# A change to a kernel

A Trainium2 kernel in Tile for eight cores. Each change is traced through the code before it is run; then its result is given, and at the end why.

## The inputs

From the reference program:

~~~python
D_MODEL = 1024
BATCH = 1
SEQ = 1024
DEPTH = 1
MIX_WIDTH = D_MODEL
GLA_WIDTH = MIX_WIDTH // 2
POOL_WIDTH = MIX_WIDTH - GLA_WIDTH
GLA_HEADS = 4
GLA_DV = GLA_WIDTH // GLA_HEADS
GLA_DK = GLA_DV // 2
GLA_KEY_WIDTH = GLA_HEADS * GLA_DK
GLA_GATE_RANK = 16
GLA_TAU = 16.0
GLA_CHUNK = 64
POOL_WINDOWS = (2, 4, 8, 16)
POOL_GROUPS = len(POOL_WINDOWS)
POOL_GROUP_WIDTH = POOL_WIDTH // POOL_GROUPS
PEER_HEADS = 8
PEER_NKEYS = 128
PEER_EXPERTS = PEER_NKEYS * PEER_NKEYS
PEER_QDIM = 256
PEER_HALF = PEER_QDIM // 2
PEER_TOPK = 16
PEER_TOKEN_BLOCK = 128
N_MOD = 6
EPS = 1e-6
IN_SIZES = (GLA_KEY_WIDTH, GLA_KEY_WIDTH, GLA_WIDTH, GLA_WIDTH, GLA_GATE_RANK, GLA_GATE_RANK, POOL_WIDTH)
IN_COLS = sum(IN_SIZES)
IN_SPLITS = tuple(int(s) for s in np.cumsum(IN_SIZES)[:-1])
kernel_name = "hybrid_gla_pool_peer_encoder_layer"
_drawn_inputs = setup_float32
def setup_float32(seed: int = 0) -> dict:
    key = jax.random.key(0)
    ks = jax.random.split(key, 24)
    L, D = DEPTH, D_MODEL
    f32 = jnp.float32
    def nrm(k, shape, scale):
        return jax.random.normal(k, shape, f32) * scale
    def gain(k, shape):
        return 1.0 + 0.01 * jax.random.normal(k, shape, f32)
    return {
        "x": jax.random.normal(ks[0], (BATCH, SEQ, D), f32),
        "c": jax.random.normal(ks[1], (BATCH, D), f32),
        "w_mod": nrm(ks[2], (L, D, N_MOD * D), 0.5 * D ** -0.5),
        "b_mod": nrm(ks[3], (L, N_MOD * D), 0.01),
        "g_pre_mix": gain(ks[4], (L, D)),
        "g_post_mix": gain(ks[5], (L, D)),
        "w_in": nrm(ks[6], (L, D, IN_COLS), D ** -0.5),
        "w_alpha_f": nrm(ks[7], (L, GLA_GATE_RANK, GLA_KEY_WIDTH), GLA_GATE_RANK ** -0.5),
        "b_alpha_f": nrm(ks[8], (L, GLA_KEY_WIDTH), 0.01),
        "w_alpha_b": nrm(ks[9], (L, GLA_GATE_RANK, GLA_KEY_WIDTH), GLA_GATE_RANK ** -0.5),
        "b_alpha_b": nrm(ks[10], (L, GLA_KEY_WIDTH), 0.01),
        "g_gla_head": gain(ks[11], (L, GLA_WIDTH)),
        "w_pool": nrm(ks[12], (L, POOL_GROUPS, POOL_GROUP_WIDTH, POOL_GROUP_WIDTH), POOL_GROUP_WIDTH ** -0.5),
        "pool_scale": gain(ks[13], (L, POOL_WIDTH)),
        "w_out": nrm(ks[14], (L, MIX_WIDTH, D), MIX_WIDTH ** -0.5),
        "g_pre_ffn": gain(ks[15], (L, D)),
        "g_post_ffn": gain(ks[16], (L, D)),
        "w_peer_q": nrm(ks[17], (L, D, PEER_HEADS * PEER_QDIM), D ** -0.5),
        "peer_sub_keys": nrm(ks[18], (L, PEER_HEADS, 2, PEER_NKEYS, PEER_HALF), PEER_HALF ** -0.5),
        "peer_u": nrm(ks[19], (L, PEER_EXPERTS, D), D ** -0.5),
        "peer_v": nrm(ks[20], (L, PEER_EXPERTS, D), PEER_HEADS ** -0.5),
    }
def setup_float32(seed=0):
    import zlib
    import numpy as np
    out = dict(_drawn_inputs(seed))
    spreads = {}
    factors = {'g_pre_mix': 2.835,
     'g_post_mix': 3.119,
     'b_alpha_f': 7.443,
     'b_alpha_b': 6.528,
     'g_gla_head': 4.303,
     'pool_scale': 3.539,
     'g_post_ffn': 8.0}
    for name, (base, spread) in spreads.items():
        noise = np.random.default_rng([zlib.crc32(name.encode()), seed]).standard_normal(out[name].shape)
        drawn = base * np.exp(spread * noise) if base else spread * noise
        out[name] = jnp.asarray(drawn.astype(out[name].dtype))
    for name, factor in factors.items():
        out[name] = (out[name] * factor).astype(out[name].dtype)
    return out
def setup_inputs():
    return {k: jnp.asarray(v).astype(jnp.bfloat16) for k, v in setup_float32(0).items()}
~~~

## The kernel

This version passes the check below. Parts that the changes do not touch are left out, as marked.

~~~python
import numpy as np
import concourse.bass as bass
from concourse import mybir
from concourse.kernels.custom_comms.mesh import (
    tile_mesh_allgather_device,
    tile_mesh_alltoall_device,
    tile_mesh_reducescatter_device,
)
A = mybir.AluOpType
AF = mybir.ActivationFunctionType
X = mybir.AxisListType.X
BF = mybir.dt.bfloat16
# ... lines 13 to 44 left out
    same = (j // 64) == (i // 64)
# ... lines 46 to 50 left out
def kernel(tc, ins, outs):
    nc = tc.nc
    V, S_, T, P, SY = nc.vector, nc.scalar, nc.tensor, nc.gpsimd, nc.sync
# ... lines 54 to 68 left out
    with tc.sbuf_pool(name="base", bufs=1) as bp, \
            tc.tile_pool(name="dram", bufs=1, space=bass.MemoryType.DRAM) as dp:
        gdr = dp.tile([16, 128], F32, name="gdr")
        zbr = dp.tile([192, 1], F32, name="zbr")
        scr = dp.tile([1, 1], F32, name="scr")
        ident = bp.tile([128, 128], F32, name="ident")
        identb = bp.tile([128, 128], BF, name="identb")
        onesf = bp.tile([128, 128], F32, name="onesf")
        UT = bp.tile([128, 8, 16, 128], BF, name="UT")
        vcol = bp.tile([128, 88], F32, name="vcol")
        mv = bp.tile([128, 48], F32, name="mv")
        xo = bp.tile([128, 1024], BF, name="xo")
        gs2 = bp.tile([128, 8], F32, name="gs2")
        gc = bp.tile([128, 16], F32, name="gc")
# ... lines 83 to 87 left out
        G2 = bp.tile([128, 1024], F32, name="G2")
        G1 = bp.tile([128, 1024], F32, name="G1")
# ... lines 90 to 96 left out
        P.affine_select(out=ident[:], in_=onesf[:], pattern=[[-1, 128]], compare_op=A.is_equal,
                        fill=0.0, base=0, channel_multiplier=1)
        V.tensor_copy(identb[:], ident[:])
        P.iota(iot[:], pattern=[[1, 128]], base=0, channel_multiplier=0)
        ps1_cm = tc.psum_pool(name="ps1", bufs=1)
        ps1 = ps1_cm.__enter__()
        pz_cm = tc.sbuf_pool(name="pz", bufs=1)
        pz = pz_cm.__enter__()
# ... lines 105 to 115 left out
        Wc = pz.tile([128, 8, 352], BF, name="Wc")
        wm2 = pz.tile([128, 4096], BF, name="wm2", tag="wm2")
        wAb = pz.tile([32, 128], BF, name="wAb")
        bab = pz.tile([128, 1], BF, name="bab")
        band = pz.tile([128, 5, 128], F32, name="band")
# ... lines 121 to 123 left out
        def vload(dst, names):
            r0 = 0
            for nm in names:
                n = ins[nm].shape[1] // 128
                SY.dma_start(out=dst[r0:r0 + n, :], in_=ins[nm][0, :].rearrange("(k p) -> k p", p=128))
                r0 += n
        xv = ins["x"][0].rearrange("(q e p) d -> p q e d", e=2, p=128)
        SY.dma_start(out=cT[:], in_=ins["c"][0, :].unsqueeze(1))
        SY.dma_start(out=wm1[:], in_=ins["w_mod"][0][:, 0:2048])
        SY.dma_start(out=xn[0][:], in_=xv[:, 0])
        SY.dma_start(out=Wc[:, :, 320:352], in_=win[:, :, 1536:1568])
        vload(vra, ("g_pre_mix", "b_mod"))
        SY.dma_start(out=wAb[0:16, 0:64], in_=ins["w_alpha_f"][0][:, bass.ds(hd * 64, 64)])
        SY.dma_start(out=wAb[16:32, 64:128], in_=ins["w_alpha_b"][0][:, bass.ds(hd * 64, 64)])
# ... lines 138 to 141 left out
        S_.activation(cth[:], c32[:], AF.Tanh)
        V.scalar_tensor_tensor(c32[:], cth[:], 1.0, c32[:], A.add, A.mult)
        V.tensor_copy(chl[:, 0:1], c32[:])
        V.tensor_tensor(chl[:, 1:2], c32[:], chl[:, 0:1], A.subtract)
        modp = pz.tile([128, 48], F32, name="modp")
        mg1 = pz.tile([128, 8, 16], F32, name="mg1")
        mg2 = bp.tile([128, 8, 32], F32, name="mg2")
        def mod_part(wmt, o, n, dst):
            mps = ps1.tile([128, 512], F32, name="mps", tag="zn", bufs=2)
            for j in range(n):
                T.matmul(mps[:, 2 * j:2 * j + 2], wmt[:, j * 128:(j + 1) * 128], chl[:], start=True, stop=True)
            V.tensor_reduce(modp[:, o:o + n], mps[:, 0:2 * n].rearrange("p (j t) -> p j t", t=2), X, A.add)
            tile_mesh_allgather_device(tc, dst[:], modp[:, o:o + n], "R p f -> S p R f", replica_groups=RG, stream=nxt())
        def mod_sum(src, o, n):
            V.tensor_reduce(mv[:, o:o + n], src[:].rearrange("p R f -> p f R"), X, A.add)
            V.tensor_tensor(mv[:, o:o + n], mv[:, o:o + n], vcol[:, 8 + o:8 + o + n], A.add)
        mod_part(wm1, 0, 16, mg1)
        SY.dma_start(out=scr[:], in_=modp[0:1, 0:1])
        xT = pz.tile([128, 8, 1024], BF, name="xT", tag="xT")
        ssx = pz.tile([128, 8], F32, name="ssx")
        junk = pz.tile([128, 1024], BF, name="junk", tag="jk")
        def x_tile(i, before=None):
            tp = ps1.tile([128, 1024], BF, name="tp", tag="tp", bufs=2)
            xi = xn[i // 2][:, i % 2, :]
            for k in range(8):
                T.transpose(tp[:, k * 128:(k + 1) * 128], xi[:, k * 128:(k + 1) * 128], identb[:])
            S_.activation(junk[:], xi, AF.Square, accum_out=ssx[:, i:i + 1])
            if before:
                before()
            V.tensor_copy(xT[:, :, i * 128:(i + 1) * 128], tp[:].rearrange("p (k t) -> p k t", k=8))
        SY.dma_start(out=xn[1][:], in_=xv[:, 1])
        SY.dma_start(out=xn[2][:], in_=xv[:, 2])
        SY.dma_start(out=xn[3][:], in_=xv[:, 3])
        SY.dma_start(out=Wc[:, :, 0:64], in_=win[:, :, bass.ds(hd * 64, 64)])
        SY.dma_start(out=Wc[:, :, 64:128], in_=win[:, :, bass.ds(hd * 64 + 256, 64)])
        SY.dma_start(out=Wc[:, :, 128:192], in_=win[:, :, bass.ds(pid * 64 + 512, 64)])
        SY.dma_start(out=Wc[:, :, 192:256], in_=win[:, :, bass.ds(pid * 64 + 1024, 64)])
        SY.dma_start(out=Wc[:, :, 256:320], in_=win[:, :, bass.ds(pid * 64 + 1568, 64)])
        SY.dma_start(out=bab[0:64, :], in_=ins["b_alpha_f"][0, bass.ds(hd * 64, 64)].unsqueeze(1))
        SY.dma_start(out=bab[64:128, :], in_=ins["b_alpha_b"][0, bass.ds(hd * 64, 64)].unsqueeze(1))
        SY.dma_start(out=glac[:], in_=glac_d[:, :])
        vload(vrb, ("g_post_mix", "g_pre_ffn", "g_post_ffn", "g_gla_head", "pool_scale"))
        SY.dma_start(out=wm2[:], in_=ins["w_mod"][0][:, 2048:6144])
        SY.dma_start(out=band[:], in_=bands_d[bass.ds(hd, 1), :, :, :].rearrange("o p a b -> (o p) a b"))
        SY.dma_start(out=xo[:], in_=ins["x"][0, bass.ds(pid * 128, 128), :])
        gsc = pz.tile([128, 8], F32, name="gsc")
# ... lines 188 to 190 left out
        W2 = pz.tile([128, 8, 2, 320], BF, name="W2")
        wA4 = pz.tile([128, 128], BF, name="wA4")
        wA = pz.tile([32, 128], F32, name="wA")
        aHL = pz.tile([128, 1024], BF, name="aHL", tag="waT")
        rstdN = pz.tile([128, 8], F32, name="rstdN")
        rbc = pz.tile([128, 1024], F32, name="rbc")
        u = [ps1.tile([64, 512], F32, name=f"u{hf}", tag=f"A{hf}", bufs=1) for hf in range(2)]
        g = [None, None]
        def u_mm(hf):
            for k in range(8):
                T.matmul(u[hf][:], Wa[:, k].rearrange("p a b -> p (a b)"), xT[:, k, hf * 512:(hf + 1) * 512],
                         start=k == 0, stop=k == 7)
        def a_hi(hf):
            S_.activation(aHL[0:64, hf * 512:(hf + 1) * 512], u[hf][:], AF.Copy)
        def a_lo(hf):
            sl = slice(hf * 512, (hf + 1) * 512)
            V.tensor_tensor(aHL[64:128, sl], u[hf][:], aHL[0:64, sl], A.subtract)
        def g_mm(hf):
            g[hf] = ps1.tile([128, 512], F32, name="g", tag="tp", bufs=2)
            T.matmul(g[hf][:], wA4[:], aHL[:, hf * 512:(hf + 1) * 512], start=True, stop=True)
        def rstd_x(hf):
            c = slice(hf * 4, hf * 4 + 4)
            V.tensor_scalar(rstdN[:, c], ssx[:, c], 1.0 / 1024, EPS, A.mult, A.add)
            P.tensor_tensor(rstdN[:, c], rstdN[:, c], nh[:, c], A.pow)
        def rb_mm(hf):
            rb = ps1.tile([128, 512], F32, name="rb", tag="zn", bufs=2)
            for i in range(4):
                T.matmul(rb[:, i * 128:(i + 1) * 128], rstdN[:, hf * 4 + i:hf * 4 + i + 1].to_broadcast([128, 128]), ident[:],
                         start=True, stop=True)
            S_.activation(rbc[:, hf * 512:(hf + 1) * 512], rb[:], AF.Copy)
        x_tile(0)
        x_tile(1)
        vps = ps1.tile([128, 1024], BF, name="vps", tag="tp", bufs=2)
        T.transpose(vps[:, 0:56], vra[:], identb[0:56, 0:56])
        V.tensor_copy(vcol[:, 0:56], vps[:, 0:56])
        wps = ps1.tile([128, 512], F32, name="wps", tag="zn", bufs=2)
        for _ in range(5):
            T.matmul(wps[:], identb[:], xT[:, 0:4, 0:128], start=True, stop=True)
# ... lines 229 to 231 left out
        mod_sum(mg1, 0, 16)
        V.scalar_tensor_tensor(gsc[:], mv[:, 8:16], 1.0, vcol[:, 0:8], A.add, A.mult)
        V.tensor_tensor(Waf[:], Wc[:, :, 320:352], gsc[:].unsqueeze(2).to_broadcast([128, 8, 32]), A.mult)
        V.tensor_copy(Wa[:, :, 0, :], Waf[:])
        V.tensor_tensor(Wa[:, :, 1, :], Waf[:], Wa[:, :, 0, :], A.subtract)
        x_tile(2)
        x_tile(3, before=lambda: rstd_x(0))
        V.tensor_copy(shl[:, :, 0], mv[:, 0:8])
        V.tensor_tensor(shl[:, :, 1], mv[:, 0:8], shl[:, :, 0], A.subtract)
        x_tile(4)
        x_tile(5)
        u_mm(0)
        x_tile(6)
        x_tile(7, before=lambda: rstd_x(1))
        a_hi(0)
        a_lo(0)
        rb_mm(0)
        u_mm(1)
        for k in range(8):
            if k < 4:
                P.tensor_scalar(W2[:, k, 0, 0:128], Wc[:, k, 0:128], gsc[:, k:k + 1], None, A.mult)
            else:
                S_.activation(W2[:, k, 0, 0:128], Wc[:, k, 0:128], AF.Copy, scale=gsc[:, k:k + 1])
            V.scalar_tensor_tensor(W2[:, k, 1, 0:128], Wc[:, k, 0:128], gsc[:, k:k + 1], W2[:, k, 0, 0:128], A.mult, A.subtract)
        a_hi(1)
        a_lo(1)
        rb_mm(1)
        g_mm(0)
        warm = pz.tile([128, 1], F32, name="warm")
        S_.activation(warm[:], nh[:, 0:1], AF.Softplus)
        zs_ = ps1.tile([128, 512], F32, name="zs_", tag="zn", bufs=2)
        for o, p, c0, c1 in ((0, 32, 320, 352), (2, 128, 0, 128), (4, 128, 128, 256), (6, 64, 256, 320)):
            for k in range(8):
                T.matmul(zs_[0:p, o:o + 2], Wc[:, k, c0:c1], shl[:, k, :], start=k == 0, stop=k == 7)
        za = pz.tile([32, 1], F32, name="za")
        zqd = pz.tile([128, 1], F32, name="zqd")
        zkd = pz.tile([128, 1], F32, name="zkd")
        zvd = pz.tile([128, 2], F32, name="zvd")
        ZB = pz.tile([128, 192], F32, name="ZB")
        V.tensor_reduce(za[:], zs_[0:32, 0:2], X, A.add)
        for o in (0, 64):
            V.tensor_reduce(zqd[o:o + 64, :], zs_[0:64, 2:4], X, A.add)
            V.tensor_reduce(zkd[o:o + 64, :], zs_[64:128, 2:4], X, A.add)
        V.tensor_reduce(zvd[:, 0:1], zs_[:, 4:6], X, A.add)
        V.tensor_reduce(zvd[0:64, 1:2], zs_[0:64, 6:8], X, A.add)
        SY.dma_start(out=zbr[0:128, :], in_=zvd[:, 0:1])
        SY.dma_start(out=zbr[128:192, :], in_=zvd[0:64, 1:2])
        SY.dma_start(out=ZB[:], in_=zbr[:, :].rearrange("a b -> b a").to_broadcast([128, 192]))
        g_mm(1)
        nba = pz.tile([128, 1], F32, name="nba")
        pa_cm.__exit__(None, None, None)
        pw_cm = tc.sbuf_pool(name="pw", bufs=1, side="right", reuse_waits="tile")
        pw = pw_cm.__enter__()
        wout = pw.tile([128, 8, 1024], BF, name="wout")
        wpool = pw.tile([128, 4, 128], BF, name="wpool")
        skT = pw.tile([128, 16, 128], BF, name="skT")
        sk = pw.tile([128, 16, 128], BF, name="sk")
        uv = ins["peer_u"][0].rearrange("(j p) d -> p j d", p=128)
        us = [pw.tile([128, 2, 1024], BF, name=f"us{n}") for n in range(4)]
        def u_load(j2):
            SY.dma_start(out=us[j2][:], in_=uv[:, 2 * j2:2 * j2 + 2, :])
        for j2 in range(4):
            u_load(j2)
        SY.dma_start(out=wpool[:], in_=ins["w_pool"][0].rearrange("g c d -> c g d"))
        SY.dma_start(out=sk[:], in_=ins["peer_sub_keys"][0].rearrange("h s n d -> n (h s) d"))
        for q in range(2):
            SY.dma_start(out=wout[:, 4 * q:4 * q + 4, :],
                         in_=ins["w_out"][0].rearrange("(k p) n -> p k n", p=128)[:, 4 * q:4 * q + 4, :])
        units = [16, 17] + list(range(16))
        turn = [0]
        def u_units(n, eng=None):
            for _ in range(n):
                if not units:
                    return
                j = units.pop(0)
                tp = ps1.tile([128, 1024], BF, name="tp", tag="tp", bufs=2)
                src = us[j // 2][:, j % 2, :] if j < 16 else sk[:, (j - 16) * 8:(j - 16) * 8 + 8, :].rearrange("p a b -> p (a b)")
                for k in range(8):
                    T.transpose(tp[:, k * 128:(k + 1) * 128], src[:, k * 128:(k + 1) * 128], identb[:])
                dst = UT[:, :, j, :] if j < 16 else skT[:, (j - 16) * 8:(j - 16) * 8 + 8, :]
                turn[0] += 1
                if eng == "A" or (eng is None and turn[0] % 2):
                    S_.activation(dst, tp[:].rearrange("p (k t) -> p k t", k=8), AF.Copy)
                else:
                    V.tensor_copy(dst, tp[:].rearrange("p (k t) -> p k t", k=8))
        zu = ps1.tile([128, 512], F32, name="zu", tag="zn", bufs=2)
        T.matmul(zu[:, 0:1], wA[:], za[:], start=True, stop=True)
        V.scalar_tensor_tensor(nba[:], zu[:, 0:1], -1.0, bab[:], A.mult, A.subtract)
        sp = pz.tile([128, 1024], F32, name="sp", tag="g1")
# ... lines 321 to 326 stand in the diff
            S_.activation(sp[:, sl], sp[:, sl], AF.Softplus, scale=-1.0, bias=nba[:, 0:1])
        qk = ps1.tile([128, 1024], F32, name="qk", tag="B", bufs=1)
        def qk_mm(hf, hl, ks=range(8)):
            for k in ks:
                T.matmul(qk[:, hf * 512:(hf + 1) * 512], W2[:, k, hl, 0:128], xT[:, k, hf * 512:(hf + 1) * 512],
# ... lines 332 to 413 stand in the diff
            for i in range(4):
                sl = slice((hf * 4 + i) * 128, (hf * 4 + i + 1) * 128)
                T.matmul(sf[:, i, :], k2[0:64, sl], q2[0:64, sl], start=True, stop=True)
                T.matmul(sb[:, i, :], k2[64:128, sl], q2[64:128, sl], start=True, stop=True)
# ... lines 418 to 468 stand in the diff
        def band_mm(i, m, src, last=False):
            prods = ((0, 0), (0, 1), (1, 0)) if m in (0, 2) else ((0, 0), (0, 1))
            for n, (bh, zh) in enumerate(prods):
                T.matmul(pp[:, i, :], bandb[:, bh, m, :], pzb[:, zh, src, :], start=first[0],
                         stop=last and n == len(prods) - 1)
                first[0] = False
        for i in range(8):
            band_mm(i, 0 if i == 0 else (2 if i == 7 else 1), i)
            if i > 0:
                band_mm(i, 3, i - 1, last=i == 7)
            if i < 7:
# ... lines 480 to 487 stand in the diff
                rows = slice(64 if n == 0 else 0, 64 if n == 15 else 128)
                T.matmul(O[e * 64:e * 64 + 64, i, :], q2[rows, n * 64:n * 64 + 64],
                         Sx[rows, n + 1:n + 1 + 1024 - 15:16], start=False, stop=i == 7)
        S_.activation(osq, O[:], AF.Square)
# ... lines 492 to 497 stand in the diff
        wq = p2.tile([128, 8, 2048], BF, name="wq")
        us += [p2.tile([128, 2, 1024], BF, name=f"us{n}") for n in range(4, 8)]
        wqv = ins["w_peer_q"][0].rearrange("(k p) n -> p k n", p=128)
        SY.dma_start(out=wq[:, 0:1, :], in_=wqv[:, 0:1, :])
        for j2 in range(4, 8):
            u_load(j2)
        for k in range(1, 8):
            SY.dma_start(out=wq[:, k:k + 1, :], in_=wqv[:, k:k + 1, :])
        mh = p2.tile([128, 8, 128], BF, name="mh")
        ml = p2.tile([128, 8, 128], BF, name="ml")
        ph = p2.tile([128, 4, 128], BF, name="ph")
        pl = p2.tile([128, 4, 128], BF, name="pl")
        junk = p2.tile([128, 1024], BF, name="junk2")
        hp = p2.tile([128, 2, 512], F32, name="hp")
        def split(dst, src, scales):
            for f in range(4):
                if f < 2:
                    S_.activation(hp[:, dst, f * 128:(f + 1) * 128], src[0][:, f, :], AF.Copy,
                                  scale=vcol[:, scales + f:scales + f + 1])
                else:
                    V.tensor_scalar(hp[:, dst, f * 128:(f + 1) * 128], src[1][:, f - 2, :],
                                    vcol[:, scales + f:scales + f + 1], None, A.mult)
            d = mh[:, dst * 4:dst * 4 + 4, :].rearrange("p a b -> p (a b)")
            V.tensor_copy(d, hp[:, dst, :])
            V.tensor_tensor(ml[:, dst * 4:dst * 4 + 4, :].rearrange("p a b -> p (a b)"), hp[:, dst, :], d, A.subtract)
        tpl = ps1.tile([128, 4, 128], F32, name="tpl", tag="tp", bufs=2)
        for f in range(4):
            T.transpose(tpl[:, f, :], rcvP[:, 2 * f:2 * f + 2, :].rearrange("p a b -> p (a b)"), ident[:])
        S_.activation(ph[:], tpl[:], AF.Copy)
        V.tensor_tensor(pl[:], tpl[:], ph[:], A.subtract)
        yt = [ps1.tile([128, 2, 128], F32, name="yt", tag="zn", bufs=2) for _ in range(2)]
        for g in range(4):
            T.matmul(yt[g // 2][:, g % 2, :], wpool[:, g, :], ph[:, g, :], start=True, stop=False)
            T.matmul(yt[g // 2][:, g % 2, :], wpool[:, g, :], pl[:, g, :], start=False, stop=True)
        split(1, yt, 84)
        del yt
        u_units(1, "A")
        mx = [ps1.tile([128, 512], F32, name=f"mx{hf}", tag=f"A{hf}", bufs=1) for hf in range(2)]
        def mix(fs, hf, start, stop):
            for hl in range(2):
                for f in fs:
                    T.matmul(mx[hf][:], (mh, ml)[hl][:, f, :], wout[:, f, hf * 512:(hf + 1) * 512],
                             start=start and f == fs[0] and hl == 0, stop=stop and f == fs[-1] and hl == 1)
        mix((4, 5, 6, 7), 0, True, False)
        rsh = p2.tile([128, 4], F32, name="rsh")
        rv = rcvG[:].rearrange("p (h e) f -> p h e f", e=2)
        onN = p2.tile([128, 4, 2, 64], F32, name="onN")
        V.tensor_tensor(rsh[:], rv[:, :, 0, 64], rv[:, :, 1, 64], A.add)
        V.tensor_scalar(rsh[:], rsh[:], 1.0 / 128, EPS, A.mult, A.add)
        P.tensor_tensor(rsh[:], rsh[:], nh[:, 0:4], A.pow)
        V.tensor_tensor(onN[:], rv[:, :, :, 0:64], rsh[:].unsqueeze(2).unsqueeze(3).to_broadcast([128, 4, 2, 64]), A.mult)
        ton = [ps1.tile([128, 2, 128], F32, name="ton", tag="zn", bufs=2) for _ in range(2)]
        for f in range(4):
            T.transpose(ton[f // 2][:, f % 2, :], onN[:, f, :, :].rearrange("p a b -> p (a b)"), ident[:])
        mix((4, 5, 6, 7), 1, True, False)
        split(0, ton, 80)
        del ton
        sm = p2.tile([128, 8], F32, name="sm")
        def rstd(dst, a):
            V.tensor_tensor(dst, sm[:, a:a + 1], sm[:, a + 1:a + 2], A.add)
            V.tensor_scalar(dst, dst, 1.0 / 1024, EPS, A.mult, A.add)
            P.tensor_tensor(dst, dst, nh[:, 0:1], A.pow)
        mg = p2.tile([128, 1024], F32, name="mg")
        for hf in range(2):
            sl = slice(hf * 512, (hf + 1) * 512)
            mix((0, 1, 2, 3), hf, False, True)
            S_.activation(junk[:, sl], mx[hf][:], AF.Square, accum_out=sm[:, hf:hf + 1])
            if hf:
                rstd(sm[:, 2:3], 0)
            V.tensor_tensor(mg[:, sl], mx[hf][:], G1[:, sl], A.mult)
        u_units(2, "A")
        for hf in range(2):
            sl = slice(hf * 512, (hf + 1) * 512)
            V.scalar_tensor_tensor(x1[:, sl], mg[:, sl], sm[:, 2:3], xo[:, sl], A.mult, A.add)
            S_.activation(junk[:, sl], x1[:, sl], AF.Square, accum_out=sm[:, 4 + hf:5 + hf])
        u_units(1, "V")
        rstd(sm[:, 6:7], 4)
        u_units(3, "A")
        h2n = p2.tile([128, 1024], F32, name="h2n")
        h2lo = p2.tile([128, 8, 128], BF, name="h2lo")
        h2f = p2.tile([128, 8, 128], F32, name="h2f")
        th2s = []
        for hf in range(2):
            V.tensor_scalar(h2n[:, hf * 512:(hf + 1) * 512], x1[:, hf * 512:(hf + 1) * 512], sm[:, 6:7], None, A.mult)
            th2 = ps1.tile([128, 4, 128], F32, name="th2", tag="zn", bufs=2)
            for i in range(4):
                T.transpose(th2[:, i, :], h2n[:, (hf * 4 + i) * 128:(hf * 4 + i + 1) * 128], ident[:])
            th2s.append(th2)
            for i in range(4):
                k = hf * 4 + i
                if hf == 0:
                    S_.activation(h2hi[:, k, :], th2[:, i, :], AF.Identity, scale=gs2[:, k:k + 1], bias=mv[:, 24 + k:25 + k])
                else:
                    V.tensor_scalar(h2hi[:, k, :], th2[:, i, :], gs2[:, k:k + 1], mv[:, 24 + k:25 + k], A.mult, A.add)
        tile_mesh_allgather_device(tc, h2a[:].rearrange("p k (R t) -> p k R t", R=8), h2hi[:],
                                   "R p k t -> S p k R t", replica_groups=RG, stream=nxt())
        for hf in range(2):
            for i in range(4):
                k = hf * 4 + i
                if hf == 0:
                    S_.activation(h2f[:, k, :], th2s[hf][:, i, :], AF.Identity, scale=gs2[:, k:k + 1], bias=mv[:, 24 + k:25 + k])
                else:
                    V.tensor_scalar(h2f[:, k, :], th2s[hf][:, i, :], gs2[:, k:k + 1], mv[:, 24 + k:25 + k], A.mult, A.add)
        del th2s, th2
        V.tensor_tensor(h2lo[:], h2f[:], h2hi[:], A.subtract)
        dbg("x1", x1[:]); dbg("h2hi", h2hi[:]); dbg("h2lo", h2lo[:])
        u_units(2, "A")
# ... lines 605 to 607 left out
        def s_mm(g):
            qh, ql = qhl[g]
            spn = ps1.tile([128, 4, 128], F32, name="spn", tag="tp", bufs=2)
# ... lines 611 to 613 left out
            V.scalar_tensor_tensor(sP[:, g * 4:g * 4 + 4, :], spn[:].bitcast(I32), -128,
                                   iot[:, None, :].to_broadcast([128, 4, 128]), A.bitwise_and, A.bitwise_or)
# ... lines 616 to 620 left out
        for g in range(4):
            qp = ps1.tile([128, 4, 128], F32, name="qp", tag="zn", bufs=2)
            for m in range(4):
                for hl, k in [(0, k) for k in range(8)] + ([(1, k) for k in range(8)] if g else []):
                    T.matmul(qp[:, m, :], wq[:, k, (g * 4 + m) * 128:(g * 4 + m + 1) * 128],
                             (h2hi, h2lo)[hl][:, k, :], start=k + hl == 0 and (g > 0 or m == 0), stop=k + hl == 8)
                if g and m == 1:
                    s_mm(g - 1)
                elif g and m % 2 == 0:
                    u_units(1, "A")
# ... lines 631 to 636 left out
            S_.activation(qh[:], qp[:], AF.Copy)
            V.tensor_tensor(ql[:], qp[:], qh[:], A.subtract)
            qhl[g] = (qh, ql)
        u_units(32, "A")
# ... lines 641 to 645 left out
        with tc.sbuf_pool(name="p3", bufs=1, reuse_waits="tile") as p3, tc.psum_pool(name="ps3", bufs=1, reuse_waits="tile") as ps3, \
# ... lines 647 to 657 left out
            def a_blocks(n):
                for _ in range(n):
# ... lines 660 to 666 left out
                    S_.activation(Ag[:, hf * 4:hf * 4 + 4, j, :], pa_[:], AF.Gelu)
            a_blocks(8)
            with tc.sbuf_pool(name="pt", bufs=1, reuse_waits="tile") as pt:
# ... lines 670 to 677 left out
                for dst, src in ((cand, vv), (code, ixf)):
                    o = 0
                    for a, n in ((0, 16), (1, 8), (2, 5), (3, 4), (4, 3), (5, 2), (6, 2), (7, 2)):
                        V.tensor_tensor(dst[:, :, o:o + n], src[:, :, 1, 0:n],
                                        src[:, :, 0, a:a + 1].to_broadcast([128, 8, n]), A.add)
                        o += n
                    V.tensor_tensor(dst[:, :, 42:50], src[:, :, 0, 8:16], src[:, :, 1, 0:1].to_broadcast([128, 8, 8]), A.add)
                c8 = pt.tile([128, 8, 16], F32, name="c8")
                ct = pt.tile([128, 8, 50], F32, name="ct")
                def top16(dst, src):
                    for h in range(8):
                        V.max(dst[:, h, 0:8], src[:, h, :])
                        V.match_replace(ct[:, h, :], dst[:, h, 0:8], src[:, h, :], -3.0e38)
                        V.max(dst[:, h, 8:16], ct[:, h, :])
                pos = pt.tile([128, 50], F32, name="pos")
                posk = pt.tile([128, 50], F32, name="posk")
                P.iota(pos[:], pattern=[[-1, 50]], base=63, channel_multiplier=0, allow_small_or_imprecise_dtypes=True)
                V.tensor_scalar(posk[:], pos[:], 16384.0, None, A.mult)
                V.tensor_tensor(code[:], code[:], posk[:, None, :].to_broadcast([128, 8, 50]), A.add)
# ... lines 697 to 699 left out
                V.tensor_tensor(ex[:], cand[:], c1[:].to_broadcast([128, 8, 50]), A.subtract)
                S_.activation(ex[:], ex[:], AF.Exp)
# ... lines 702 to 704 left out
                V.tensor_tensor(msk[:], cand[:], c8[:, :, 15:16].to_broadcast([128, 8, 50]), A.is_ge)
                V.tensor_tensor(code[:], code[:], msk[:], A.mult)
                V.scalar_tensor_tensor(ex[:], ex[:], 0.5, pos[:, None, :].to_broadcast([128, 8, 50]), A.mult, A.add)
# ... lines 708 to 723 left out
                V.tensor_tensor(kg[:], kg[:], pf[:], A.subtract)
                zs = pt.tile([128, 8], F32, name="zs")
                V.tensor_reduce(zs[:], kg[:], X, A.add)
                V.reciprocal(zs[:], zs[:])
                V.tensor_tensor(i12[:, 2, :].rearrange("p (a b) -> p a b", b=16), kg[:],
                                zs[:].unsqueeze(2).to_broadcast([128, 8, 16]), A.mult)
# ... lines 730 to 738 left out
            with tc.sbuf_pool(name="pe", bufs=1, reuse_waits="tile") as pe:
                Gr = [pe.tile([128, 8, 16, 32], BF, name=f"Gr{n}") for n in range(NP)]
                def c_mul(pn, hf, jh):
                    sel = (slice(None), slice(hf * 4, hf * 4 + 4), slice(jh * 8, jh * 8 + 8))
                    a = Ag[sel + (slice(pn * 32, pn * 32 + 32),)]
                    V.tensor_tensor(a, a, Gr[pn][sel], A.mult)
                with tc.sbuf_pool(name="pg", bufs=1, reuse_waits="tile") as pg:
                    io3 = pg.tile([128, 128, CH], BF, name="io3")
                    P.iota(io3[:], pattern=[[1, 128], [0, CH]], base=0, channel_multiplier=0,
                           allow_small_or_imprecise_dtypes=True)
                    for pn in range(NP):
# ... lines 750 to 753 left out
                        for q in range(32 // CH):
# ... lines 755 to 758 left out
                            V.tensor_tensor(E1[:], io3[:], i1T[:, None, t0:t0 + CH].to_broadcast(bsh), A.is_equal)
                            V.tensor_tensor(E2[:], io3[:], i2T[:, None, t0:t0 + CH].to_broadcast(bsh), A.is_equal)
                            V.tensor_tensor(E2[:], E2[:], gT[:, None, t0:t0 + CH].to_broadcast(bsh), A.mult)
                            for b in range(CH // 4):
# ... lines 763 to 770 left out
                                S_.activation(Gs[:].rearrange("p s j t -> p (s j) t")[:, :, tt:tt + 4],
                                              gq[:].rearrange("p t e -> p e t"), AF.Copy)
# ... lines 773 to 782 left out
                with tc.sbuf_pool(name="py", bufs=1, reuse_waits="tile") as py:
                    ob = py.tile([128, 1024], BF, name="ob")
                    sm2 = py.tile([128, 4], F32, name="sm2")
                    jk = py.tile([128, 1024], BF, name="jk")
# ... lines 787 to 797 left out
                    for t in range(16):
                        SY.dma_start(out=G2t[t * 4:t * 4 + 4, :], in_=gdr[8:16, :].rearrange("(a e) d -> a (e d)", e=2))
# ... lines 800 to 808 left out
                    def b_piece(c, q, after=None, then=None):
# ... lines 810 to 814 left out
                        for a in range(nd):
# ... lines 816 to 821 left out
                            S_.activation(Y[:, :, a, :] if c < 3 else Yt[:, :, :, a], ypv, AF.Copy)
# ... lines 823 to 826 left out
                    def tree(c, q):
# ... lines 828 to 831 left out
                        V.tensor_tensor(r4[:, :, 0:w], f[:, 0:4], f[:, 4:8], A.add)
                        V.tensor_tensor(r4[:, 0:2, 0:w], r4[:, 0:2, 0:w], r4[:, 2:4, 0:w], A.add)
                        V.tensor_tensor(rb[:, 0:w], r4[:, 0, 0:w], r4[:, 1, 0:w], A.add)
# ... lines 835 to 850 left out
                    def finish(c):
                        t0, n = CHK[c]
                        ts = slice(t0, t0 + n)
                        for dq in range(2):
                            sl = slice(dq * 512, (dq + 1) * 512)
                            S_.activation(jk[ts, sl], y2[dq][ts], AF.Square, accum_out=sm2[ts, dq:dq + 1])
                            V.tensor_tensor(yg[ts, sl], y2[dq][ts], G2[ts, sl], A.mult)
                        V.tensor_tensor(sm2[ts, 2:3], sm2[ts, 0:1], sm2[ts, 1:2], A.add)
                        S_.activation(sm2[ts, 3:4], sm2[ts, 2:3], AF.Sqrt, scale=1.0 / 1024, bias=epst[ts, 0:1])
                        V.reciprocal(sm2[ts, 3:4], sm2[ts, 3:4])
                        V.scalar_tensor_tensor(ob[ts], yg[ts], sm2[ts, 3:4], x1[ts], A.mult, A.add)
                    def send(c):
                        t0, n = CHK[c]
                        ts = slice(t0, t0 + n)
# ... lines 865 to 868 left out
                    S_.activation(sm2[:, 0:1], epst[:], AF.Sqrt)
# ... lines 870 to 887 left out
                    S_.activation(jk[0:64, 0:256], y3[0:64], AF.Square, accum_out=sm2[0:64, 3:4])
                    T.matmul(sq[:], blk[:], sm2[0:64, 3:4], start=True, stop=True)
                    V.tensor_tensor(ygt[:], y3[0:64], G2t[:], A.mult)
                    S_.activation(sm2[0:64, 2:3], sq[:], AF.Sqrt, bias=epst[0:64, 0:1])
                    ot = py.tile([64, 8, 256], BF, name="ot")
                    with tc.collective(replica_groups=RG, shared_outs=[ot[:]], sems=1, stream=nxt()) as cc:
                        (recv,) = cc.sems
                        V.reciprocal(sm2[0:64, 2:3], sm2[0:64, 2:3])
                        V.scalar_tensor_tensor(obt[:], ygt[:], sm2[0:64, 2:3], x1t[:], A.mult, A.add)
# ... lines 897 to 899 left out
~~~

## The check

Each version is built for the chip and then run in the instruction-level simulator with its race detector on. The run must end, and the outputs must be finite and agree with the reference within bounds. A version can fail by a data race, a semaphore race, a deadlock, NaN or inf, wrong values, a read of memory that it has not written, or a refusal by the build. The simulator fills memory that was never written with NaN and refuses most reads of bytes that still belong to an earlier tile. Tile gives a tile its slot at its first write; tiles of one tag take their slots in the order in which the code first writes them, while other ready work may be reordered; a deadlock over slots is found when the kernel is built. The race detector takes semaphore waits and drains, with what follows from them, as order. Queue order serves between TensorE's matmuls and transposes, except in the row-tile case below; on another engine it does not order a compute instruction's write after an earlier compute instruction's read, whatever the distance. It also counts as data races, when nothing orders them, two engines on one PSUM bank and 32-partition quadrant, reads included; two matmuls from different row tiles of one tiling mode into one bank and quadrant; and two Pool instructions in which different Q7 cores both read or both write the same 16 partitions, the cores being counted from each operand's start partition. A wait on an engine's compute instruction covers its earlier compute instructions. Most reads of SBUF or PSUM bytes last written under another tensor's name are refused, padding included.

## Change 1, to the kernel above

~~~diff
--- before.py
+++ after.py
@@ -321,6 +321,14 @@
         Bc = pz.tile([128, 1024], F32, name="Bc", tag="Bc")
         eb = pz.tile([128, 1032], F32, name="eb", tag="g2")
         enb = pz.tile([128, 1024], F32, name="enb", tag="g3")
+        w2t = pz.tile([128, 2, 192], F32, name="w2t", tag="jk")
+        def w2_hi(ks):
+            for k in ks:
+                S_.activation(W2[:, k, 0, 128:320], Wc[:, k, 128:320], AF.Copy, scale=gsc[:, k:k + 1])
+                if k < 6:
+                    P.tensor_scalar(w2t[:, k % 2, :], Wc[:, k, 128:320], gsc[:, k:k + 1], None, A.mult)
+                    P.tensor_tensor(W2[:, k, 1, 128:320], w2t[:, k % 2, :], W2[:, k, 0, 128:320], A.subtract)
+        w2_hi(range(3))
         for hf in range(2):
             sl = slice(hf * 512, (hf + 1) * 512)
             V.tensor_tensor(sp[:, sl], g[hf][:], rbc[:, sl], A.mult)
@@ -332,82 +340,97 @@
                          start=k + hl == 0, stop=k + hl == 8)
         qk_mm(0, 0)
         qk_mm(0, 1)
-        for k in range(8):
-            S_.activation(W2[:, k, 0, 128:320], Wc[:, k, 128:320], AF.Copy, scale=gsc[:, k:k + 1])
+        w2_hi(range(3, 8))
         for hf in range(2):
             sl = slice(hf * 512, (hf + 1) * 512)
             V.tensor_tensor_scan(Bc[0:64, sl], glac[0:64, 256:768], sp[0:64, sl], 0.0, A.mult, A.add)
             V.tensor_tensor_scan(Bc[64:128, sl][:, ::-1], glac[64:128, 256:768], sp[64:128, sl][:, ::-1], 0.0, A.mult, A.add)
-            if hf == 0:
-                mod_part(wm2, 16, 32, mg2)
-        for k in range(8):
+        for k in range(6, 8):
             V.scalar_tensor_tensor(W2[:, k, 1, 128:320], Wc[:, k, 128:320], gsc[:, k:k + 1], W2[:, k, 0, 128:320],
                                    A.mult, A.subtract)
+        mod_part(wm2, 16, 32, mg2)
         S_.activation(eb[:, 0:1024], Bc[:], AF.Exp, scale=-1.0 / 16)
         S_.activation(enb[:], Bc[:], AF.Exp, scale=1.0 / 16)
         vpb = ps1.tile([128, 1024], BF, name="vpb", tag="tp", bufs=2)
         T.transpose(vpb[:, 0:32], vrb[:], identb[0:32, 0:32])
         qk_mm(1, 0)
         qk_mm(1, 1)
-        zN = pz.tile([128, 8, 192], F32, name="zN")
-        def z_tile(i):
-            zn = ps1.tile([128, 512], F32, name="zn", tag="zn", bufs=2)
-            for k in range(8):
-                for hl in range(2):
-                    T.matmul(zn[:, 0:192], xT[:, k, i * 128:(i + 1) * 128], W2[:, k, hl, 128:320],
-                             start=k + hl == 0, stop=k + hl == 8)
-            if i < 6:
-                S_.activation(zN[:, i, :], zn[:, 0:192], AF.Copy, scale=rstdN[:, i:i + 1])
-                P.tensor_tensor(zN[:, i, :], zN[:, i, :], ZB[:], A.add)
-            else:
-                V.scalar_tensor_tensor(zN[:, i, :], zn[:, 0:192], rstdN[:, i:i + 1], ZB[:], A.mult, A.add)
         q2 = pz.tile([128, 1024], F32, name="q2")
         k2 = pz.tile([128, 1024], F32, name="k2")
         gam = pz.tile([128, 16], F32, name="gam")
         gz = pz.tile([128, 16], F32, name="gz")
-        for dst, o in ((k2, 64), (q2, 0)):
-            for hf in range(2):
-                sl = slice(hf * 512, (hf + 1) * 512)
-                V.tensor_tensor(dst[o:o + 64, sl], qk[o:o + 64, sl], rbc[o:o + 64, sl], A.mult)
-        z_tile(0)
-        S_.activation(k2[0:64, :], k2[64:128, :], AF.Copy)
-        z_tile(1)
-        S_.activation(q2[64:128, :], q2[0:64, :], AF.Copy)
-        z_tile(2)
-        ebv = eb[:, 0:1024].rearrange("p (n c) -> p n c", c=64)
-        V.tensor_copy(gam[0:64, :], ebv[0:64, :, 63])
-        V.tensor_copy(gam[64:128, :], ebv[64:128, :, 0])
-        V.tensor_copy(gz[:], gam[:])
-        V.memset(gz[0:64, 0:1], 0.0)
-        V.memset(gz[64:128, 15:16], 0.0)
-        V.scalar_tensor_tensor(k2[:], k2[:], zkd[:, 0:1], enb[:], A.add, A.mult)
-        ke = pz.tile([128, 1024], F32, name="ke", tag="g1")
-        V.tensor_tensor(ke[:].rearrange("p (n c) -> p n c", c=64), k2[:].rearrange("p (n c) -> p n c", c=64),
-                        gam[:].unsqueeze(2).to_broadcast([128, 16, 64]), A.mult)
-        V.scalar_tensor_tensor(q2[:], q2[:], zqd[:, 0:1], eb[:, 0:1024], A.add, A.mult)
+        gz3 = pz.tile([128, 64, 16], F32, name="gz3", tag="g1")
+        for hf in range(2):
+            sl = slice(hf * 512, (hf + 1) * 512)
+            V.tensor_tensor(k2[64:128, sl], qk[64:128, sl], rbc[64:128, sl], A.mult)
+            V.tensor_tensor(q2[0:64, sl], qk[0:64, sl], rbc[0:64, sl], A.mult)
+            S_.activation(k2[0:64, sl], k2[64:128, sl], AF.Copy)
+            S_.activation(q2[64:128, sl], q2[0:64, sl], AF.Copy)
+            if hf == 0:
+                ebv = eb[:, 0:1024].rearrange("p (n c) -> p n c", c=64)
+                V.tensor_copy(gam[0:64, :], ebv[0:64, :, 63])
+                V.tensor_copy(gam[64:128, :], ebv[64:128, :, 0])
+                V.tensor_copy(gz[:], gam[:])
+                V.memset(gz[0:64, 0:1], 0.0)
+                V.memset(gz[64:128, 15:16], 0.0)
+            V.scalar_tensor_tensor(k2[:, sl], k2[:, sl], zkd[:, 0:1], enb[:, sl], A.add, A.mult)
+            V.scalar_tensor_tensor(q2[:, sl], q2[:, sl], zqd[:, 0:1], eb[:, sl], A.add, A.mult)
         V.tensor_copy(vcol[:, 56:88], vpb[:, 0:32])
-        mod_sum(mg2, 16, 32)
-        V.tensor_tensor(gc[:, 0:8], mv[:, 16:24], vcol[:, 56:64], A.mult)
-        V.tensor_tensor(gc[:, 8:16], mv[:, 40:48], vcol[:, 72:80], A.mult)
-        V.scalar_tensor_tensor(gs2[:], mv[:, 32:40], 1.0, vcol[:, 64:72], A.add, A.mult)
+        S_.activation(gz3[:], gz[:, None, :].to_broadcast([128, 64, 16]), AF.Copy)
+        zN = pz.tile([128, 8, 192], F32, name="zN")
         keN = pz.tile([128, 8, 128], F32, name="keN", tag="Bc")
-        for hf in range(2):
+        pzb = pz.tile([128, 2, 8, 64], BF, name="pzb", tag="waT")
+        bandb = pz.tile([128, 2, 5, 128], BF, name="bandb", tag="Wu")
+        def z_cols(c0, hf):
+            zn = ps1.tile([128, 8, 64], F32, name="zn", tag="zn", bufs=2)
+            for i in range(4):
+                for k in range(8):
+                    for hl in range(2):
+                        T.matmul(zn[:, i, :], xT[:, k, (hf * 4 + i) * 128:(hf * 4 + i + 1) * 128],
+                                 W2[:, k, hl, 128 + c0:192 + c0], start=k + hl == 0, stop=k + hl == 8)
+            for i in range(4):
+                t = hf * 4 + i
+                if c0 == 0:
+                    V.scalar_tensor_tensor(zN[:, t, 0:64], zn[:, i, :], rstdN[:, t:t + 1], ZB[:, 0:64], A.mult, A.add)
+                else:
+                    S_.activation(zN[:, t, c0:c0 + 64], zn[:, i, :], AF.Copy, scale=rstdN[:, t:t + 1])
+            if c0:
+                hs = slice(hf * 4, hf * 4 + 4)
+                P.tensor_tensor(zN[:, hs, c0:c0 + 64], zN[:, hs, c0:c0 + 64],
+                                ZB[:, None, c0:c0 + 64].to_broadcast([128, 4, 64]), A.add)
+            if c0 == 128:
+                S_.activation(pzb[:, 0, hs], zN[:, hs, 128:192], AF.Copy)
+                P.tensor_tensor(pzb[:, 1, hs], zN[:, hs, 128:192], pzb[:, 0, hs], A.subtract)
+        def k_nat(hf):
             kp = ps1.tile([128, 512], F32, name="kp", tag="tp", bufs=2)
             for i in range(4):
-                T.transpose(kp[:, i * 128:(i + 1) * 128], ke[:, (hf * 4 + i) * 128:(hf * 4 + i + 1) * 128], ident[:])
+                T.transpose(kp[:, i * 128:(i + 1) * 128], k2[:, (hf * 4 + i) * 128:(hf * 4 + i + 1) * 128], ident[:])
             S_.activation(keN[:, hf * 4:hf * 4 + 4, :].rearrange("p a b -> p (a b)"), kp[:], AF.Copy, scale=0.125)
-        u_units(1, "A")
-        z_tile(3)
-        bandb = pz.tile([128, 2, 5, 128], BF, name="bandb", tag="Wu")
-        pzb = pz.tile([128, 2, 8, 64], BF, name="pzb", tag="waT")
-        P.tensor_copy(bandb[:, 0], band[:])
-        P.tensor_tensor(bandb[:, 1], band[:], bandb[:, 0], A.subtract)
-        z_tile(4)
+        z_cols(0, 0)
+        k_nat(0)
+        z_cols(0, 1)
+        k_nat(1)
         Ust = pz.tile([128, 1024], F32, name="Ust", tag="g3")
-        U2 = ps1.tile([128, 2, 8, 64], F32, name="U2", tag="B", bufs=1)
-        U2b = [ps1.tile([128, 2, 64], F32, name=f"U2b{e}", tag=f"A{e}", bufs=1) for e in range(2)]
         GS = pz.tile([128, 2, 8, 128], F32, name="GS", tag="wm2")
         sc, t2 = GS[:, 0], GS[:, 1]
+        U2 = ps1.tile([128, 2, 512], F32, name="U2", tag="B", bufs=1)
+        U2b = [ps1.tile([128, 512], F32, name=f"U2b{e}", tag=f"A{e}", bufs=1) for e in range(2)]
+        Us4 = Ust[:].rearrange("p (v i e) -> p v i e", i=8, e=2)
+        gm = gam[:].rearrange("p (i e) -> p i e", e=2)
+        for hf in range(2):
+            for i in range(4):
+                for e in range(2):
+                    o = e * 64
+                    T.matmul((U2[:, e] if hf == 0 else U2b[e][:])[:, i * 64:(i + 1) * 64], keN[o:o + 64, hf * 4 + i, :],
+                             zN[o:o + 64, hf * 4 + i, 0:64], start=True, stop=True)
+            for e in range(2):
+                V.tensor_tensor(Us4[:, :, hf * 4:hf * 4 + 4, e],
+                                (U2[:, e] if hf == 0 else U2b[e][:])[:, 0:256].rearrange("p (i v) -> p v i", v=64),
+                                gm[:, hf * 4:hf * 4 + 4, e].unsqueeze(1).to_broadcast([128, 64, 4]), A.mult)
+        Sx = pz.tile([128, 1032], F32, name="Sx", tag="g2")
+        gzf = gz3[:].rearrange("p v n -> p (v n)")
+        V.tensor_tensor_scan(Sx[0:64, 2:1026], gzf[0:64, :], Ust[0:64, :], 0.0, A.mult, A.add)
+        V.tensor_tensor_scan(Sx[64:128, 0:1024][:, ::-1], gzf[64:128, ::-1], Ust[64:128, ::-1], 0.0, A.mult, A.add)
         def scores(hf):
             sf = ps1.tile([128, 4, 128], F32, name="sf", tag="tp", bufs=2)
             sb = ps1.tile([128, 4, 128], F32, name="sb", tag="tp", bufs=2)
@@ -418,51 +441,18 @@
             hs = slice(hf * 4, hf * 4 + 4)
             V.tensor_tensor(sc[:, hs, :], sf[:], glac[:, None, 0:128].to_broadcast([128, 4, 128]), A.mult)
             V.tensor_tensor(t2[:, hs, :], sb[:], glac[:, None, 128:256].to_broadcast([128, 4, 128]), A.mult)
-        def u2_mm(i):
-            for e in range(2):
-                o = e * 64
-                T.matmul(U2[:, e, i, :] if i < 6 else U2b[e][:, i - 6, :], keN[o:o + 64, i, :], zN[o:o + 64, i, 0:64], start=True, stop=True)
+        P.tensor_copy(bandb[:, 0], band[:])
+        P.tensor_tensor(bandb[:, 1], band[:], bandb[:, 0], A.subtract)
+        z_cols(128, 0)
+        z_cols(128, 1)
         scores(0)
-        for i in range(4):
-            u2_mm(i)
-        gt = ps1.tile([128, 512], F32, name="gt", tag="tp", bufs=2)
-        T.transpose(gt[0:16, 0:128], gc[:], ident[:])
-        gct = pz.tile([16, 128], F32, name="gct", tag="jk")
-        S_.activation(gct[:], gt[0:16, 0:128], AF.Copy)
-        SY.dma_start(out=gdr[:], in_=gct[:])
-        SY.dma_start(out=G1[:], in_=gdr[0:8, :].flatten().unsqueeze(0).to_broadcast([128, 1024]))
-        SY.dma_start(out=G2[:], in_=gdr[8:16, :].flatten().unsqueeze(0).to_broadcast([128, 1024]))
-        u_units(1, "A")
-        z_tile(5)
-        u2_mm(4)
-        u_units(1, "A")
-        z_tile(6)
+        z_cols(64, 0)
+        z_cols(64, 1)
         scores(1)
-        u2_mm(5)
-        z_tile(7)
-        Us = Ust[:]
-        Uv = U2[:].rearrange("p e i v -> p v i e")
-        Us4 = Us.rearrange("p (v i e) -> p v i e", i=8, e=2)
-        V.tensor_copy(Us4[:, :, 0:6], Uv[:, :, 0:6])
-        u2_mm(6)
-        u2_mm(7)
-        GB = pz.tile([128, 4, 1024], F32, name="GB", tag="xT")
-        Sx = pz.tile([128, 1032], F32, name="Sx", tag="g2")
-        th = GB[:, 2, 0:512].rearrange("p (a b) -> p a b", a=8)
-        osq = GB[:, 2, 512:1024].rearrange("p (a b) -> p a b", a=8)
-        gz3 = GB[:, 3, :].rearrange("p (v n) -> p v n", n=16)
-        S_.activation(gz3, gz[:, None, :].to_broadcast([128, 64, 16]), AF.Copy)
-        gzf = GB[:, 3, :]
-        for e in range(2):
-            V.tensor_copy(Us4[:, :, 6:8, e], U2b[e][:].rearrange("p i v -> p v i"))
-        S_.activation(pzb[:, 0], zN[:, :, 128:192], AF.Copy)
-        P.tensor_tensor(pzb[:, 1], zN[:, :, 128:192], pzb[:, 0], A.subtract)
-        V.tensor_tensor_scan(Sx[0:64, 2:1026], gzf[0:64, :], Us[0:64, :], 0.0, A.mult, A.add)
-        V.tensor_tensor_scan(Sx[64:128, 0:1024][:, ::-1], gzf[64:128, ::-1], Us[64:128, ::-1], 0.0, A.mult, A.add)
-        O = ps1.tile([128, 8, 64], F32, name="O", tag="zn", bufs=2)
-        for i in range(8):
-            T.matmul(O[:, i, :], sc[:, i, :], zN[:, i, 0:64], start=i == 0, stop=False)
-            T.matmul(O[:, i, :], t2[:, i, :], zN[:, i, 0:64], start=False, stop=False)
+        mod_sum(mg2, 16, 32)
+        V.tensor_tensor(gc[:, 0:8], mv[:, 16:24], vcol[:, 56:64], A.mult)
+        V.tensor_tensor(gc[:, 8:16], mv[:, 40:48], vcol[:, 72:80], A.mult)
+        V.scalar_tensor_tensor(gs2[:], mv[:, 32:40], 1.0, vcol[:, 64:72], A.add, A.mult)
         payP = pz.tile([128, 8, 64], F32, name="payP", tag="jk")
         pp = ps1.tile([128, 8, 64], F32, name="pp", tag="zn", bufs=2)
         first = [True]
@@ -480,8 +470,15 @@
                 band_mm(i, 4, i + 1)
         S_.activation(payP[:], pp[:], AF.Copy)
         tile_mesh_alltoall_device(tc, rcvP[:], payP[:], replica_groups=RG, stream=nxt())
+        GB = pz.tile([128, 1024], F32, name="GB", tag="xT")
+        th = GB[:, 0:512].rearrange("p (a b) -> p a b", a=8)
+        osq = GB[:, 512:1024].rearrange("p (a b) -> p a b", a=8)
         S_.activation(th, zN[:, :, 64:128], AF.Tanh, scale=0.5)
         V.scalar_tensor_tensor(th, th, 1.0, zN[:, :, 64:128], A.add, A.mult)
+        O = ps1.tile([128, 8, 64], F32, name="O", tag="zn", bufs=2)
+        for i in range(8):
+            T.matmul(O[:, i, :], sc[:, i, :], zN[:, i, 0:64], start=i == 0, stop=False)
+            T.matmul(O[:, i, :], t2[:, i, :], zN[:, i, 0:64], start=False, stop=False)
         for i in range(8):
             for e in range(2):
                 n = 2 * i + e
@@ -492,6 +489,14 @@
         V.scalar_tensor_tensor(payG[:, :, 0:64], O[:], 0.5, th, A.mult, A.mult)
         V.tensor_reduce(payG[:, :, 64], osq, X, A.add)
         tile_mesh_alltoall_device(tc, rcvG[:], payG[:], replica_groups=RG, stream=nxt())
+        gt = ps1.tile([128, 512], F32, name="gt", tag="tp", bufs=2)
+        T.transpose(gt[0:16, 0:128], gc[:], ident[:])
+        gct = pz.tile([16, 128], F32, name="gct", tag="gct")
+        S_.activation(gct[:], gt[0:16, 0:128], AF.Copy)
+        SY.dma_start(out=gdr[:], in_=gct[:])
+        SY.dma_start(out=G1[:], in_=gdr[0:8, :].flatten().unsqueeze(0).to_broadcast([128, 1024]))
+        SY.dma_start(out=G2[:], in_=gdr[8:16, :].flatten().unsqueeze(0).to_broadcast([128, 1024]))
+        u_units(4, "A")
         pz_cm.__exit__(None, None, None)
         p2_cm = tc.sbuf_pool(name="p2", bufs=1, reuse_waits="tile")
         p2 = p2_cm.__enter__()
~~~

### Trace

1. Hunks in order.
   - Hunk 1 adds `w2t` (pz, tag "jk", 1536 bytes) and `w2_hi`, which writes `W2[:, k, 0/1, 128:320]`, and calls it for k = 0..2.
   - Hunk 2a calls `w2_hi(range(3, 8))`, leaves the VectorE residual for k = 6, 7 and moves `mod_part(wm2, 16, 32, mg2)` down.
   - Hunk 2b removes `z_tile` and `ke`. It handles q2/k2 per half and puts `gz3` in tag "g1".
   - Hunk 2c adds `z_cols` (PSUM tag "zn") and `k_nat` (tag "tp").
   - Hunk 2d reshapes `U2` (tag "B") and `U2b` (tags "A0"/"A1"), scales into `Ust` by `gam`, and moves the `Sx` scans up.
   - Hunk 3 moves bandb, scores, `mod_sum` and gc; it removes `u2_mm` and the old `gt`/`gct`, GB and O blocks.
   - Hunk 4 makes `GB` [128, 1024] in tag "xT" and puts O after the pooling part.
   - Hunk 5 puts `gt`, `gct` (own tag), the gate DMAs and `u_units(4, "A")` before the exit of pz.

2. `w2_hi` coverage. Calls give k = 0,1,2 and then 3..7, so ACT writes the high part of all eight. For k < 6 Pool writes `W2[:, k, 1, 128:320]`; `for k in range(6, 8)` on VectorE writes 6 and 7. Each slice has one writer before `z_cols`. Pool operands are all SBUF, starting at partition 0: `Wc` bf16, `gsc` fp32 [128,1], output fp32. The subtract mixes fp32 and bf16, as Pool already does for `bandb`. Legal.

3. Does `w2t[:, k % 2, :]` get overwritten too early? k=0 writes slot 0, k=1 slot 1, k=2 slot 0 again. The k=1 subtract must wait for the k=1 multiply, since Pool needs a wait between dependent instructions (the Trainium skill's GPSIMD page). In code order that multiply follows the k=0 subtract, so the wait covers the read of slot 0 before k=2 writes it. k=5 reuses k=3's slot past the k=4 subtract likewise. Under another interleaving, the write-after-read on one tile is a dependency Tile tracks. The slot's previous owner is `junk`, last written in `x_tile(7)`; `payP` comes next in code order and is written after the last `w2t` read. 2048 bytes hold all three.

4. `mod_part` moved: `mps` now follows `zu` and precedes all `zn` tiles in tag "zn". `wm2` is read there, and `GS` (tag "wm2", 8192 bytes both) is first written in `scores(0)`, later. The collectives keep their order: mg2, rcvP, rcvG. `mod_sum(mg2, ...)` still precedes every reader of `gc` and `gs2`.

5. q2/k2 per half. hf=0: VectorE writes `k2[64:128, 0:512]` from PSUM and `rbc`; ACT copies it to `k2[0:64, 0:512]`; the scalar_tensor_tensor then covers 128 rows. The ACT copy reads before the in-place update, and Tile orders that. hf=1 does columns 512:1024. `gam` reads `eb` columns 63 mod 64 and 0 mod 64 over the whole width, after both Exp activations. VectorE reads of qk's hf=0 bank can meet TensorE only on the hf=1 bank. No VectorE instruction has two SBUF tensor inputs in different quadrants.

6. `gz3` in "g1": `sp` is last read by the Bc scans, which the Exps and then `gam`, `gz` follow, so `gz3` depends on them anyway. It is fully written: 64 × 16 = 1024. `gz[0:64, 0]` and `gz[64:128, 15]` are zero, giving the reset between v rows.

7. `z_cols` has `start=k + hl == 0` for each i in one bank. Does i=1's start spoil i=0? Group i=0 ends with its sixteenth matmul (k=7, hl=1) before i=1 begins; the start clears bits, not data, so the finished columns 0:64 stay. i=3 uses columns 192:256. Columns 256:512 are neither written nor read. W2 columns for c0 = 0, 64, 128 are 128:192, 192:256, 256:320, which match v, gate and pool. The bias slice `ZB[:, None, c0:c0 + 64]` matches too.

8. zN readers: U2 and O read 0:64 (calls with c0=0, both halves); `pzb` reads 128:192, and `band_mm` comes after both c0=128 calls; `th` reads 64:128 after both c0=64 calls. pzb tiles 0..3 and 4..7 are both written. All closed.

9. State algebra. Earlier `ke = k2 * gam`, transposed and scaled by 0.125. Now `keN` is k2 transposed times 0.125 and `Ust` = U × gam. gam depends on key row p and chunk n = 2i+e; U's output partition is the key row, and `gm[:, i, e]` takes chunk 2i+e. First trip hf=0, i=0, e=0 is chunk 0; last hf=1, i=7, e=1 is chunk 15. `(i v) -> p v i` over columns 0:256 gives [128,64,4], matching both other operands. The eight (hf, i) × e entries fill Ust wholly. The result is the same in exact arithmetic.

10. Row tiles: `keN[o:o + 64]` with o=0 and o=64 are different row tiles. e=0 writes `U2[:, 0]`, e=1 `U2[:, 1]`; each row is 512 fp32 = 2048 bytes, so separate banks. hf=1 uses `U2b[0]` and `U2b[1]`, again separate. The PSUM page forbids different row tiles in one bank, and here no bank gets both. VectorE's read of e=0 meets writes only in other banks. Tag "B" remains two banks, after qk; "A0"/"A1" follow `u` and precede `mx`.

11. `Sx` in "g2" is written after `eb`'s last read (q2 update, hf=1); `Ust` in "g3" after `enb`'s. Reads of Sx: n=0 rows 64:128 columns 1,17,..,1009, inside 0:1024; n=1 row 0:64 columns 2..1010, inside 2:1026; n=15 rows 0:64 columns 16..1024. All written under that name. `keN` in "Bc" is written after both Exps.

12. PSUM slots. "tp": g0, g1, vpb, kp, kp, sf, sb, sf, sb, gt, then unit tiles. vpb's reader, the vcol copy, precedes kp's slot need and waits on nothing in tp. "zn": six zn tiles, pp, O; each is evacuated by instructions that need no later zn or tp tile. No cycle appears.

13. `GB` in "xT": 4096 bytes in a 16384-byte slot, first written by `th` after the last `z_cols`. th and osq are disjoint halves. `gct` adds 512 bytes to pz; the total cannot be formed from printed lines, and growth is small. Its DMA read ends before pz's space is reused through tile waits.

14. `u_units(4, "A")` pops 16, 17, 0, 1 and needs sk and `us[0]`, which are loaded in pw. Later calls reach j=8 only after `us +=`. `z_tile`, `u2_mm`, `Us`, `Uv` and `ke` have no printed user left; payG's definition is left out.

15. Weighing: no fault appeared. The riskiest new access is the U2/U2b pair of row tiles, closed by `U2[:, e] if hf == 0 else U2b[e][:]`, which gives each row tile its own bank. Next is the reuse of `w2t`, closed by Pool's dependent wait. The remaining doubt is the 512 bytes and unseen names. The forecast is that the version should pass.

Verdict before the run: it passes the check (chance of passing: 87 in 100).

### Result

The version passed the check.

## Why change 1 passed

A near version deadlocked:

~~~text
concourse.bass_interp.DeadlockException: Deadlock detected!
Tile sb_947 (needed by I-949, InstMatmult from kernel.py::439) is waiting for a slot of tag 'tp' of pool 'ps1' (bufs=2); all of that tag's slots are held by sf_946, vpb_577.
If the tiles on a line above must be live at the same time, raise bufs= for their tag or give some of them another tag.
Core 0, ins I-950, InstMatmult from kernel.py::438 deadlocked waiting for instruction I-949, InstMatmult from kernel.py::439 to start in instruction I-950
Core 0, ins I-951, InstMatmult from kernel.py::439 deadlocked waiting for instruction I-949, InstMatmult from kernel.py::439 to start in instruction I-951
[cut]
~~~

From that version to this one:

~~~diff
--- before.py
+++ after.py
@@ -376,4 +376,5 @@
             V.scalar_tensor_tensor(k2[:, sl], k2[:, sl], zkd[:, 0:1], enb[:, sl], A.add, A.mult)
             V.scalar_tensor_tensor(q2[:, sl], q2[:, sl], zqd[:, 0:1], eb[:, sl], A.add, A.mult)
+        V.tensor_copy(vcol[:, 56:88], vpb[:, 0:32])
         S_.activation(gz3[:], gz[:, None, :].to_broadcast([128, 64, 16]), AF.Copy)
         zN = pz.tile([128, 8, 192], F32, name="zN")
@@ -449,5 +450,4 @@
         z_cols(64, 1)
         scores(1)
-        V.tensor_copy(vcol[:, 56:88], vpb[:, 0:32])
         mod_sum(mg2, 16, 32)
         V.tensor_tensor(gc[:, 0:8], mv[:, 16:24], vcol[:, 56:64], A.mult)
~~~

The easiest place to break was tag "tp" of pool `ps1`, with two slots. From `g_mm` on, its printed order is g, g, `vpb`, two `kp`, then `sf` and `sb` of `scores(0)`. The `kp` tiles can pass one at a time through a single slot, but `scores` needs two at once. Its loop alternates `T.matmul(sf[:, i, :]` and `T.matmul(sb[:, i, :]`, and in this kernel TensorE keeps them in the written order (by the message the next `sf` matmul waits for the `sb` matmul before it to start), so `sf` is not finished, and cannot be released, until `sb` has a slot.

This version reads `vpb` with `V.tensor_copy(vcol[:, 56:88], vpb[:, 0:32])` before `gz3`, `z_cols`, `k_nat` and `scores`, so that slot is free in time. The near version differs only in placing that copy after `scores(1)`. Its message has `sb_947` waiting while "all of that tag's slots are held by sf_946, vpb_577". I-950, at the `sf` matmul line, waits for I-949, the `sb` matmul. Likely this is `scores(0)`, with the copy behind VectorE's reads of `sf` and `sb`.

The message gives the slot rule; the order of first writes is the check's. The near version never became a program, so nothing of it reaches a chip.

The trace in hindsight. The forecast was right. Step 12 decided it: "vpb's reader, the vcol copy, precedes kp's slot need and waits on nothing in tp". It did not spell out that `sf` and `sb` must be live together, which is what makes an unread `vpb` fatal. One reason in step 3 goes too far: the GPSIMD page asks for a wait where a Pool instruction reads partitions that a different core wrote, and here each core reads back its own 16 partitions. The order that step 3 concludes still holds, because Tile tracks the dependencies on `w2t`. Step 13's space doubt and step 14's doubt over unseen names, `payG` among them, are settled for this build: it was accepted and ran. Step 13 could not form the pz total and step 14 lacked `payG`'s definition, both because of left-out lines. The pass says nothing about the chip itself.

To carry over. When a change moves the reader of a PSUM tile in a two-slot tag, check that it stands before any code that must hold two tiles of that tag at once, as the alternating `sf` and `sb` matmuls do.
